# Two-layer transformer trunk with latent, sparse and stick-breaking attention

A Trainium2 kernel in Tile, and a series of changes to it. Each change is traced through the code, then its result is given.

The kernel runs two layers over 1024 tokens in two halves of 512. `weave` interleaves a dense generator (projections, feed-forward, gating) with an attention generator, and both emit work for the PE, ACT, DVE, POOL and the sync DMA queue. Attention is paced in numbered steps: each step emits PE work from `prod`, then loads from `load`, then evacuations from `post` for the following step, while `topk` runs in the background. Tiles share a few slots per tag, and DRAM scratch carries projections from the dense side to attention and `mix` back. Tile derives every semaphore from tile accesses, and the engines named in `MANUAL`, the PE and the DVE, also keep their written order.

## The kernel

This version passes the check below.

~~~python
import math
from contextlib import ExitStack
import concourse.bass as bass
import concourse.tile as tile
from concourse import mybir
from concourse._compat import with_exitstack
F32 = mybir.dt.float32
R = mybir.dt.float32r
BF = mybir.dt.bfloat16
I32 = mybir.dt.int32
AF = mybir.ActivationFunctionType
ALU = mybir.AluOpType
AX = mybir.AxisListType
T = 1024
D = 1024
DT = D // 128
NT = T // 128
DEPTH = 2
HALF = 512
F = 2816
FT = F // 128
FG = 4
PLE = 256
TOPK = 256
EPS = 1e-6
NEG = -1e30
BUCKETS = 32
MLA_H, DSA_H, SB_H, IDX_H = 6, 5, 5, 8
O_CQ, O_CKV, O_KR, O_DQ, O_DK, O_DV, O_IQ, O_IK, O_IW, O_SQ, O_SK, O_SV = (
    0, 384, 640, 672, 992, 1056, 1120, 1632, 1696, 1704, 2024, 2344)
D_IN = 2664
MIX_ORDER = (6, 7, 0, 1, 2, 3, 4, 5)
TC_ARGS = {"schedule_with_timeline_sim": True}
MANUAL = {mybir.EngineType.PE, mybir.EngineType.DVE}
TOPK_RATE = (0.8, 1.3)
BUBBLE = 14
LAG = (3, 3)
DENSE = {"in": 1272, "full": 2729, "last": 2123}
ATT = (256, 500)
TOPK_W = (51, 157)
def f32(ap):
    return ap.bitcast(F32)
def weave(main, side, main_total, side_total):
    credit, left, side_left = 0.0, float(main_total), float(side_total)
    live = True
    for w in main:
        if live:
            credit += w * side_left / max(left, 1.0)
            while credit > 0:
                v = next(side, -1)
                if v is None:
                    credit = 0.0
                elif v < 0:
                    live, credit = False, 0.0
                else:
                    credit -= v
                    side_left = max(side_left - v, 0.0)
        left -= w
    if live:
        for v in side:
            assert v is not None
@with_exitstack
def trunk(ctx: ExitStack, tc, x, p, w_in, attn_norm, mla_q_norm, mla_w_uq, mla_kv_norm, mla_w_ukv,
          rel_bias, w_o, ffn_norm, w_gate, w_up, w_down, ple_norm, w_ple_gate, w_ple_proj, final_norm,
          rope, buckets, swap, out):
    nc = tc.nc
    PE, ACT, DVE, POOL = nc.tensor, nc.scalar, nc.vector, nc.gpsimd
    def pool(name, bufs=1, **kw):
        return ctx.enter_context(tc.tile_pool(name=name, bufs=bufs, **kw))
    const = pool("const")
    wp = pool("wp", 2)
    dp = pool("dp", 2)
    ap = pool("ap", 1)
    sm = pool("sm", 4)
    PS = bass.MemoryType.PSUM
    psS, psT, psO, psD = pool("psS", 2, space=PS), pool("psT", 1, space=PS), pool("psO", 1, space=PS), pool("psD", 2, space=PS)
    dram = pool("dram", 1, space=bass.MemoryType.DRAM)
    def scratch(name, *shape):
        return dram.tile(list(shape), F32, name=name)
    def S_tile():
        return psS.tile([128, 2, HALF], F32, name="S")
    def T_tile():
        return psT.tile([128, HALF], F32, name="T")
    def D_tile():
        return psD.tile([128, HALF], F32, name="D")
    def act_tile(dt=R):
        return dp.tile([128, HALF], dt, name="act", bufs=25)
    def h_tile():
        return dp.tile([128, HALF], F32, name="h", bufs=8)
    def tmp_tile(dt=F32):
        return dp.tile([128, HALF], dt, name="tmp", bufs=4)
    def stage_tile():
        return dp.tile([128, HALF], F32, name="stg", bufs=3)
    def rr_tile():
        return dp.tile([128, HALF], F32, name="rr", bufs=2)
    done = {}
    def counted(g, name):
        done[name] = 0.0
        for w in g:
            done[name] += w or 0
            yield w
    identF = const.tile([128, 128], F32, name="identF")
    POOL.memset(identF, 0.0)
    POOL.affine_select(identF, identF, pattern=[[-1, 128]], compare_op=ALU.not_equal, fill=1.0,
                       base=0, channel_multiplier=1)
    identB = const.tile([128, 128], BF, name="identB")
    DVE.tensor_copy(identB, identF)
    flipF = const.tile([128, 128], F32, name="flipF")
    POOL.memset(flipF, 0.0)
    POOL.affine_select(flipF, flipF, pattern=[[1, 128]], compare_op=ALU.not_equal, fill=1.0,
                       base=-127, channel_multiplier=1)
    flipR = const.tile([128, 128], R, name="flipR")
    DVE.tensor_copy(flipR, flipF)
    maskF = const.tile([128, 128], F32, name="maskF")
    POOL.memset(maskF, 0.0)
    POOL.affine_select(maskF, maskF, pattern=[[-1, 128]], compare_op=ALU.is_ge, fill=NEG,
                       base=0, channel_multiplier=1)
    maskC = const.tile([128, 128], BF, name="maskC")
    DVE.tensor_copy(maskC, maskF)
    maskS = const.tile([128, 128], BF, name="maskS")
    POOL.memset(maskS, 0.0)
    POOL.affine_select(maskS, maskS, pattern=[[-1, 128]], compare_op=ALU.is_gt, fill=NEG,
                       base=0, channel_multiplier=1)
    ones = const.tile([128, 1], F32, name="ones")
    DVE.memset(ones, 1.0)
    zeros = const.tile([128, 128], F32, name="zeros")
    DVE.memset(zeros, 0.0)
    s_q = const.tile([128, 1], F32, name="s_q")
    DVE.memset(s_q, 0.125)
    s_qk = const.tile([128, 1], F32, name="s_qk")
    DVE.memset(s_qk, 1.0)
    DVE.memset(s_qk[:64], 0.125)
    swp = const.tile([104, 128], F32, name="swp")
    def load_x(half):
        xt = []
        for t in range(4):
            r = slice((half * 4 + t) * 128, (half * 4 + t + 1) * 128)
            pair = []
            for c in range(2):
                a = act_tile(F32)
                nc.sync.dma_start(a, x[0, r, c * HALF:(c + 1) * HALF])
                pair.append(a)
            xt.append(pair)
        return xt
    xt = load_x(0)
    gains = {}
    GR = 3 * DEPTH * DT + DT + DEPTH * 5
    gall = const.tile([128, GR], F32, name="gall")
    gtmp = tmp_tile()
    r = 0
    for nm, src, k in (("attn", attn_norm, DT), ("ffn", ffn_norm, DT), ("ple", ple_norm, DT),
                       ("q", mla_q_norm, 3), ("kv", mla_kv_norm, 2)):
        n = DEPTH * k
        nc.sync.dma_start(gtmp[r:r + n, :128], src.rearrange("l (t p) -> (l t) p", p=128))
        for i in range(DEPTH):
            gains[nm, i] = gall[:, r + i * k:r + (i + 1) * k]
        r += n
    nc.sync.dma_start(gtmp[r:r + DT, :128], final_norm.rearrange("(t p) -> t p", p=128))
    gains["final"] = gall[:, r:r + DT]
    ps = D_tile()
    PE.transpose(ps[:, :GR], gtmp[:GR, :128], identF[:GR, :GR])
    DVE.tensor_copy(gall, ps[:, :GR])
    def split_w(raw, shape):
        hi = wp.tile(shape, R, name="wh")
        lo = wp.tile(shape, R, name="wl")
        ACT.copy(hi, raw)
        POOL.tensor_tensor(lo, raw, f32(hi), op=ALU.subtract)
        return hi, lo
    def load_cols(segs, kt):
        w = sum(s.shape[1] for s in segs)
        raw = wp.tile([128, kt, w], F32, name="wr", bufs=3)
        c = 0
        for s in segs:
            nc.sync.dma_start(raw[:, :, c:c + s.shape[1]], s.rearrange("(k p) m -> p k m", p=128))
            c += s.shape[1]
        return split_w(raw, [128, kt, w])
    later = []
    def gemm(ps, w, act, kt, m0=0, m=128, first=True, last=True):
        wh, wl = w
        for k in range(kt):
            ah, al = act[k]
            a, b = wh[:, k, m0:m0 + m], wl[:, k, m0:m0 + m]
            PE.matmul(ps, a, ah, start=first and k == 0, stop=False)
            PE.matmul(ps, a, al, start=False, stop=False)
            PE.matmul(ps, b, ah, start=False, stop=last and k == kt - 1)
            yield 3
            if k == 3:
                flush()
    def flush():
        while later:
            later.pop(0)()
    def split(src, hi, lo):
        ACT.copy(hi, src)
        DVE.tensor_sub(lo, src, f32(hi))
    def rstd_of(acc, width, scale=1.0):
        ps = D_tile()
        for t in range(4):
            PE.matmul(ps[:, t:t + 1], acc[:, t * 128:(t + 1) * 128], ones, start=True, stop=True)
        ms = sm.tile([128, 4], F32, name="ms")
        DVE.tensor_scalar(ms, ps[:, :4], 1.0 / width, EPS, op0=ALU.mult, op1=ALU.add)
        y = sm.tile([128, 4], F32, name="rstd")
        a = sm.tile([128, 4], F32, name="rtmp")
        DVE.tensor_scalar(a.bitcast(I32), ms.bitcast(I32), 1, None, op0=ALU.logical_shift_right)
        DVE.tensor_scalar(y.bitcast(I32), a.bitcast(I32), -1.0, float(0x5f3759df), op0=ALU.mult, op1=ALU.add)
        for _ in range(3):
            DVE.tensor_mul(a, y, y)
            DVE.scalar_tensor_tensor(a, a, -0.5, ms, op0=ALU.mult, op1=ALU.mult)
            DVE.scalar_tensor_tensor(y, a, 1.5, y, op0=ALU.add, op1=ALU.mult)
        if scale != 1.0:
            DVE.tensor_scalar(y, y, scale, None, op0=ALU.mult)
        return y
    def replicate(r):
        ps = D_tile()
        for t in range(4):
            PE.transpose(ps[:, t * 128:(t + 1) * 128], r[:, t:t + 1].to_broadcast([128, 128]), identF)
        return ps
    class Norm:
        def __init__(self, n):
            self.n, self.acc, self.src = n, rr_tile(), []
        def tile(self, src):
            if not self.src:
                ACT.activation(self.acc, src, AF.Square)
            else:
                sq = tmp_tile()
                ACT.activation(sq, src, AF.Square)
                POOL.tensor_tensor(self.acc, self.acc, sq, op=ALU.add)
            self.src.append(src)
        def rstd(self, scale=1.0):
            return rstd_of(self.acc, 128 * self.n, scale)
        def split(self, gain, res):
            flush()
            yield BUBBLE
            r = self.rstd()
            yield BUBBLE
            ps = replicate(r)
            rr = rr_tile()
            ACT.copy(rr, ps)
            for d, s in enumerate(self.src):
                y = tmp_tile()
                DVE.scalar_tensor_tensor(y, s, gain[:, d:d + 1], rr, op0=ALU.mult, op1=ALU.mult)
                hi, lo = act_tile(), act_tile()
                split(y, hi, lo)
                res.append((hi, lo))
            yield BUBBLE
    h_d = {i: scratch(f"h{i}", DT, 128, HALF) for i in range(2)}
    sc = {}
    for L in range(DEPTH):
        for i in range(2):
            k = (L, i)
            sc["iq", k] = [scratch(f"iq{L}{i}{j}", 128, HALF) for j in range(4)]
            sc["dq", k] = [scratch(f"dq{L}{i}{j}", 128, HALF) for j in range(3)]
            sc["dk", k] = scratch(f"dk{L}{i}", 64, HALF)
            sc["kr", k] = scratch(f"kr{L}{i}", 32, HALF)
            sc["sb", k] = [scratch(f"sb{L}{i}{j}", 128, HALF) for j in range(SB_H)]
            sc["v", k] = [scratch(f"v{L}{i}{j}", 128, 2, 4, 64) for j in range(3)]
            sc["mq", k] = [scratch(f"mq{L}{i}{j}", 128, HALF) for j in range(MLA_H)]
            sc["mk", k] = [scratch(f"mk{L}{i}{j}", 128, HALF) for j in range(3)]
            sc["mv", k] = [scratch(f"mv{L}{i}{j}", 128, 2, 4, 64) for j in range(3)]
            sc["mix", k] = [scratch(f"mix{L}{i}{j}", 128, HALF) for j in range(DT)]
            sc["iw", k] = const.tile([128, 4, 8], F32, name=f"iw{L}{i}")
    tb_d = scratch("tb", DSA_H, 384)
    stored = set()
    def store(dst, src, *key):
        nc.sync.dma_start(dst, src)
        stored.add(key)
    def values(X, dst, *key):
        ps = D_tile()
        for t in range(4):
            PE.transpose(ps[:, t * 128:(t + 1) * 128], X[:, t * 128:(t + 1) * 128], identF)
        v = stage_tile()
        ACT.copy(v.rearrange("p (h t c) -> p t h c", h=2, t=4), ps.rearrange("p (t h c) -> p t h c", h=2, t=4))
        store(dst, v.rearrange("p (h t c) -> p h t c", h=2, t=4), *key)
    def in_projection(L, half, norm):
        k = (L, half)
        hn = []
        yield from norm.split(gains["attn", L], hn)
        for d in range(DT):
            nc.sync.dma_start(h_d[half][d], norm.src[d])
        def proj(X, cols, scale=None, to=None, m=128):
            w = load_cols([w_in[L, :, a:b] for a, b in cols], DT)
            ps = D_tile()
            yield from gemm(ps[:m], w, hn, DT, m=m)
            if scale is None:
                ACT.copy(X[:m], ps[:m])
            else:
                ACT.activation(X[:m], ps[:m], AF.Copy, scale=scale)
            if to is not None:
                kind, j = to
                store(sc[kind, k][j], X, kind, k, j)
        yield from proj(stage_tile(), [(O_DQ + 256, O_DQ + 320), (O_IK, O_IK + 64)], s_qk, ("dq", 2))
        X = tmp_tile()
        yield from proj(X, [(O_DK, O_DK + 64), (O_KR, O_KR + 32), (O_IW, O_IW + 8)], m=104)
        store(sc["dk", k], X[:64], "dk", k)
        def rotated_keys(X=X):
            ps = D_tile()
            PE.matmul(ps, swp, X[:104], start=True, stop=True)
            cs = tmp_tile()
            nc.sync.dma_start(cs, rope[:, half * HALF:(half + 1) * HALF])
            kr = tmp_tile()
            DVE.tensor_mul(kr[64:96], ps[96:128], cs[96:128])
            DVE.tensor_mul(cs[64:96], X[64:96], cs[64:96])
            DVE.tensor_add(kr[64:96], kr[64:96], cs[64:96])
            store(sc["kr", k], kr[64:96], "kr", k)
            ps = D_tile()
            for t in range(4):
                PE.transpose(ps[:, t * 104:(t + 1) * 104], X[:104, t * 128:(t + 1) * 128], identF[:104, :104])
            DVE.tensor_scalar(sc["iw", k], ps[:, :416].rearrange("p (t c) -> p t c", t=4)[:, :, 96:104],
                              IDX_H ** -0.5, None, op0=ALU.mult)
            stored.add(("iw", k))
        later.append(rotated_keys)
        for j in range(4):
            yield from proj(stage_tile(), [(O_IQ + 128 * j, O_IQ + 128 * j + 128)], s_q, ("iq", j))
        vcols = [(O_DV, O_DV + 64)] + [(O_SV + 64 * j, O_SV + 64 * j + 64) for j in range(SB_H)]
        for j in range(SB_H):
            if j % 2 == 0:
                X = stage_tile()
                yield from proj(X, vcols[j:j + 2])
                later.append(lambda X=X, j=j: values(X, sc["v", k][j // 2], "v", k, j // 2))
            yield from proj(stage_tile(), [(O_SQ + 64 * j, O_SQ + 64 * j + 64), (O_SK + 64 * j, O_SK + 64 * j + 64)],
                            s_qk, ("sb", j))
        nq, nkv = Norm(3), Norm(2)
        for j in range(2):
            X = h_tile()
            yield from proj(X, [(O_CKV + 128 * j, O_CKV + 128 * j + 128)])
            nkv.tile(X)
        for j in range(3):
            X = h_tile()
            yield from proj(X, [(O_CQ + 128 * j, O_CQ + 128 * j + 128)])
            nq.tile(X)
        ckn, cqn = [], []
        more = [([(O_DQ + 128 * j, O_DQ + 128 * j + 128)], s_q, ("dq", j)) for j in range(2)]
        for _ in nkv.split(gains["kv", L], ckn):
            if more:
                yield from proj(stage_tile(), *more.pop(0))
        for j in range(3):
            hi, lo = act_tile(), act_tile()
            g = gains["q", L][:, j:j + 1]
            ACT.activation(hi, nq.src[j], AF.Copy, scale=g)
            DVE.scalar_tensor_tensor(lo, nq.src[j], g, f32(hi), op0=ALU.mult, op1=ALU.subtract)
            cqn.append((hi, lo))
        csr = rr_tile()
        nc.sync.dma_start(csr, rope[:, half * HALF:(half + 1) * HALF])
        rq = nq.rstd(96 ** -0.5)
        for j in range(3):
            for c0, kind in ((0, "mk"), (64, "mv")):
                w = load_cols([mla_w_ukv[L, :, (2 * j + i) * 128 + c0:(2 * j + i) * 128 + c0 + 64]
                               for i in range(2)], 2)
                ps = D_tile()
                yield from gemm(ps, w, ckn, 2)
                flush()
                X = stage_tile()
                ACT.copy(X, ps)
                if kind == "mk":
                    store(sc["mk", k][j], X, "mk", k, j)
                else:
                    later.append(lambda X=X, j=j: values(X, sc["mv", k][j], "mv", k, j))
        ps = replicate(rq)
        DVE.tensor_mul(csr, ps, csr)
        for hh in range(MLA_H):
            o = hh * 96
            w = load_cols([mla_w_uq[L, :, a:b] for a, b in
                           ((o, o + 96), (o + 80, o + 96), (o + 64, o + 80))], 3)
            ps = D_tile()
            yield from gemm(ps, w, cqn, 3)
            flush()
            X = stage_tile()
            DVE.tensor_mul(X, ps, csr)
            store(sc["mq", k][hh], X, "mq", k, hh)
    def layer_rest(L, half):
        k = (L, half)
        mix = []
        for j in MIX_ORDER:
            a = tmp_tile()
            assert ("mix", k, j) in stored
            nc.sync.dma_start(a, sc["mix", k][j])
            hi, lo = act_tile(), act_tile()
            split(a, hi, lo)
            mix.append((hi, lo))
        h = []
        norm = Norm(DT)
        for m in range(DT):
            hm = h_tile()
            nc.sync.dma_start(hm, h_d[half][m])
            wh, wl = load_cols([w_o[L, :, m * 128:(m + 1) * 128]], DT)
            ps = D_tile()
            for i, j in enumerate(MIX_ORDER):
                yield from gemm(ps, (wh[:, j:j + 1], wl[:, j:j + 1]), [mix[i]], 1, first=i == 0, last=i == DT - 1)
            DVE.tensor_add(hm, hm, ps)
            h.append(hm)
            norm.tile(hm)
        hn = []
        yield from norm.split(gains["ffn", L], hn)
        norm = Norm(DT)
        pT = []
        for g0 in range(0, FT, FG):
            fs = range(g0, min(g0 + FG, FT))
            act = []
            for f in fs:
                wg = load_cols([w_gate[L, :, f * 128:(f + 1) * 128]], DT)
                pg = D_tile()
                yield from gemm(pg, wg, hn, DT)
                t = tmp_tile()
                ACT.activation(t, pg, AF.Tanh, scale=0.5)
                DVE.scalar_tensor_tensor(t, t, 1.0, pg, op0=ALU.add, op1=ALU.mult)
                wu = load_cols([w_up[L, :, f * 128:(f + 1) * 128]], DT)
                pu = D_tile()
                yield from gemm(pu, wu, hn, DT)
                DVE.scalar_tensor_tensor(t, t, 0.5, pu, op0=ALU.mult, op1=ALU.mult)
                hi, lo = act_tile(), act_tile()
                split(t, hi, lo)
                act.append((hi, lo))
            if fs[-1] == FT - 1:
                pr = wp.tile([128, 4, PLE], F32, name="wr", bufs=3)
                nc.sync.dma_start(pr, p[L, 0, half * HALF:(half + 1) * HALF].rearrange("(t p) c -> p t c", p=128))
                for j in range(2):
                    ps = D_tile()
                    for t in range(4):
                        PE.transpose(ps[:, t * 128:(t + 1) * 128], pr[:, t, j * 128:(j + 1) * 128], identF)
                    hi, lo = act_tile(), act_tile()
                    split(ps, hi, lo)
                    pT.append((hi, lo))
            else:
                yield BUBBLE / 2
            for m in range(DT):
                if m % 2 == 0:
                    wd = load_cols([w_down[L, g0 * 128:(fs[-1] + 1) * 128, m * 128:(m + 2) * 128]], len(fs))
                ps = D_tile()
                yield from gemm(ps, wd, act, len(fs), m0=(m % 2) * 128)
                DVE.tensor_add(h[m], h[m], ps)
                if fs[-1] == FT - 1:
                    norm.tile(h[m])
        hn, pp = [], []
        for _ in norm.split(gains["ple", L], hn):
            while len(pp) < (3, 6, DT)[min(len(pp) // 3, 2)]:
                m = len(pp)
                if m % 4 == 0:
                    wj = load_cols([w_ple_proj[L, :, m * 128:(m + 4) * 128]], 2)
                ps = D_tile()
                yield from gemm(ps, wj, pT, 2, m0=(m % 4) * 128)
                e = act_tile(F32)
                ACT.copy(e, ps)
                pp.append(e)
        norm = Norm(DT)
        last = L == DEPTH - 1
        for m in range(DT):
            wg = load_cols([w_ple_gate[L, :, m * 128:(m + 1) * 128]], DT)
            pg = D_tile()
            yield from gemm(pg, wg, hn, DT)
            g = tmp_tile()
            ACT.activation(g, pg, AF.Tanh, scale=0.5)
            DVE.scalar_tensor_tensor(g, g, 1.0, pp[m], op0=ALU.add, op1=ALU.mult)
            DVE.scalar_tensor_tensor(h[m], g, 0.5, h[m], op0=ALU.mult, op1=ALU.add)
            norm.tile(h[m])
            if last:
                ACT.activation(h[m], h[m], AF.Copy, scale=gains["final"][:, m:m + 1])
        if not last:
            yield from in_projection(L + 1, half, norm)
            return
        yield BUBBLE
        r = norm.rstd()
        for t in range(4):
            for c in range(2):
                ps = D_tile()
                for d in range(4):
                    PE.transpose(ps[:, d * 128:(d + 1) * 128], h[c * 4 + d][:, t * 128:(t + 1) * 128], identF)
                o = act_tile(F32)
                if c:
                    ACT.activation(o, ps, AF.Copy, scale=r[:, t:t + 1])
                else:
                    DVE.tensor_scalar(o, ps, r[:, t:t + 1], None, op0=ALU.mult)
                tt = half * 4 + t
                nc.sync.dma_start(out[0, tt * 128:(tt + 1) * 128, c * HALF:(c + 1) * HALF], o)
                yield 2
    def attention(L, half):
        k = (L, half)
        nk = HALF * (half + 1)
        tiles = [4 * half + i for i in range(4)]
        itiles = [t for t in tiles if t >= 2]
        off, o = {}, 0
        for t in itiles:
            off[t] = o
            o += 128 * (t + 1)
        isc = ap.tile([128, 3328], F32, name="isc")
        def have(*keys):
            return all(key in stored for key in keys)
        def halves(kind, *j):
            return [(kind, (L, i), *j) for i in range(half + 1)]
        def fetch_k(srcs):
            raw = ap.tile([128, T], F32, name="kraw")
            for i in range(half + 1):
                for r0, s in srcs((L, i)):
                    nc.sync.dma_start(raw[r0:r0 + s.shape[0], i * HALF:(i + 1) * HALF], s)
            def f():
                kh, kl = ap.tile([128, T], R, name="kh"), ap.tile([128, T], R, name="kl")
                split(raw[:, :nk], kh[:, :nk], kl[:, :nk])
                return kh, kl
            return f
        def fetch_q(src):
            raw = ap.tile([128, HALF], F32, name="qraw")
            nc.sync.dma_start(raw[:64], src)
            nc.sync.dma_start(raw[64:], src)
            def f():
                qs = ap.tile([128, HALF], R, name="qh", bufs=2)
                ACT.copy(qs, raw)
                DVE.tensor_sub(qs[64:], raw[64:], f32(qs[64:]))
                return qs
            return f
        def fetch_v(kind, j, i2):
            raw = ap.tile([128, NT, 64], F32, name="vraw")
            n = 4 * (half + 1)
            for i in range(half + 1):
                nc.sync.dma_start(raw[:, 4 * i:4 * i + 4, :], sc[kind, (L, i)][j][:, i2])
            def f():
                V = ap.tile([128, NT, 128], R, name="V", bufs=2)
                split(raw[:, :n], V[:, :n, :64], V[:, :n, 64:])
                return V
            return f
        def scores(t, qs, ks, extra=None):
            n = 128 * (t + 1)
            w = max(n, 256)
            np_, w = (1, w) if w <= 512 else (2, w // 2)
            ql = (t % 4) * 128
            S = S_tile()
            for i in range(np_):
                mms = [(S[:, i, :w], a[:, ql:ql + 128], b[:, i * w:i * w + w]) for a, b in zip(qs, ks)]
                if i == np_ - 1 and extra is not None:
                    mms[1:1] = extra(t, S[:, i], n - i * w)
                for j, (o, a, b) in enumerate(mms):
                    PE.matmul(o, a, b, start=j == 0, stop=j == len(mms) - 1)
            if np_ == 1:
                return S[:, 0, :n], lambda a: a[:, :n], AX.X
            return S[:, :, :w], lambda a: a[:, :n].rearrange("p (a w) -> p a w", a=2), AX.XY
        def masked(mask):
            return lambda t, S, e: [(S[:, e - 128:e], identB, mask)]
        def P_tiles(name, bufs):
            if half:
                while True:
                    yield ap.tile([128, T], F32, name=name, bufs=bufs)
            a = ap.tile([128, 2, HALF], F32, name=name, bufs=bufs)
            yield a[:, 0]
            yield a[:, 1]
        class Chunk:
            def __init__(self, head, c, mix, row):
                self.head, self.c, self.mix, self.row = head, c, mix, row
                self.n = c + 1
                self.P, self.S, self.pt = [], [None, None], {}
            def scores(self, q):
                self.S[q] = scores(2 * self.c + q, *self.head.qk())
            def piece(self, jp):
                ps = self.ps = T_tile()
                for jj in range(2):
                    for q in range(2):
                        j, t = 2 * jp + jj, 2 * self.c + q
                        o = ps[:, jj * 256 + q * 128:jj * 256 + q * 128 + 128]
                        src = zeros if j > t else self.P[q][:, j * 128:(j + 1) * 128]
                        PE.transpose(o, src, identF)
            def post_piece(self, jp):
                pt = self.pt[jp] = ap.tile([128, 2, HALF], R, name="PT", bufs=2)
                ACT.copy(pt[:, 0], self.ps)
                DVE.tensor_sub(pt[:, 1], self.ps, f32(pt[:, 0]))
            def pv(self, jp):
                if jp == 0:
                    self.O = psO.tile([128, HALF], F32, name="O")
                pt = self.pt.pop(jp)
                for jj in range(2):
                    j = 2 * jp + jj
                    for s in range(2):
                        PE.matmul(self.O[:, :256], self.head.V[:, j, :], pt[:, s, jj * 256:(jj + 1) * 256],
                                  start=j == 0 and s == 0, stop=j == 2 * self.n - 1 and s == 1)
            def out(self):
                return self.mix()[self.row:self.row + 64, (self.c % 2) * 256:(self.c % 2) * 256 + 256]
            def folded(self, dst):
                o = sm.tile([64, 256], F32, name="o", bufs=2)
                ACT.copy(o, self.O[64:128, :256])
                DVE.tensor_add(dst if dst is not None else o, self.O[:64, :256], o)
                return o
        class Softmax(Chunk):
            def post_scores(self, q):
                t = 2 * self.c + q
                S, view, axis = self.S[q]
                if q == 0:
                    self.rs = sm.tile([128, 2], F32, name="rs")
                    self.tiles = P_tiles("P", 4)
                P = next(self.tiles)
                nm = sm.tile([128, 2], F32, name="nm")
                am = self.head.addmask
                if am is None or t < 2:
                    DVE.tensor_reduce(nm[:, 0:1], S, axis=axis, op=ALU.max, negate=True)
                    src = S
                else:
                    DVE.tensor_tensor_reduce(view(P), S, view(am(t)), 1.0, NEG, op0=ALU.add,
                                             op1=ALU.max, accum_out=nm[:, 1:2])
                    DVE.tensor_scalar(nm[:, 0:1], nm[:, 1:2], -1.0, None, op0=ALU.mult)
                    src = view(P)
                ACT.activation(view(P), src, AF.Exp, bias=nm[:, 0:1], accum_out=self.rs[:, q:q + 1])
                if q == 1:
                    DVE.reciprocal(self.rs, self.rs)
                self.P.append(P)
            def norm(self):
                for q in range(2):
                    PE.transpose(self.O[:64, 256 + q * 128:384 + q * 128],
                                 self.rs[:, q:q + 1].to_broadcast([128, 64]), identF)
            def finish(self):
                o = self.folded(None)
                DVE.tensor_mul(self.out(), o, self.O[:64, 256:])
        class Stick(Chunk):
            def post_scores(self, q):
                S, view, _ = self.S[q]
                n = 128 * (2 * self.c + q + 1)
                if q == 0:
                    self.tiles, self.atiles = P_tiles("P", 4), P_tiles("A", 2)
                P, A = next(self.tiles), next(self.atiles)
                ACT.activation(view(A), S, AF.Sigmoid, scale=-1.0)
                ACT.activation(view(P), S, AF.Sigmoid)
                DVE.tensor_tensor_scan(A[:, :n][:, ::-1], A[:, :n][:, ::-1],
                                       zeros[:, 0:1].to_broadcast([128, n]),
                                       initial=1.0, op0=ALU.mult, op1=ALU.add)
                POOL.tensor_tensor(P[:, :n - 1], P[:, :n - 1], A[:, 1:n], op=ALU.mult)
                self.P.append(P)
            def norm(self):
                pass
            def finish(self):
                self.folded(self.out())
        mixes = {}
        def mix_of(i):
            def f():
                j = i // 2
                if j not in mixes:
                    mixes[j] = ap.tile([128, HALF], F32, name="mix", bufs=3)
                return mixes[j]
            return f, (i % 2) * 64
        class Head:
            addmask = v = None
            def __init__(self, kind, i, done):
                self.kind, self.i, self.done = kind, i, done
                mix, row = mix_of(i)
                self.chunks = [kind.chunk(self, c, mix, row) for c in (2 * half, 2 * half + 1)]
            def fetch_values(self):
                if self.v is not None:
                    self.fv = fetch_v(*self.v)
            def split_values(self):
                if self.v is not None:
                    self.V = self.fv()
                elif self.i > MLA_H:
                    self.V = heads[heads.index(self) - 1].V
            def store(self):
                if self.done:
                    store(sc["mix", k][self.i // 2], mixes[self.i // 2], "mix", k, self.i // 2)
        class StickHead(Head):
            chunk = Stick
            def needs(self):
                j = self.i - MLA_H - DSA_H
                return halves("sb", j) + halves("v", (j + 1) // 2)
            def fetch(self):
                j = self.i - MLA_H - DSA_H
                self.v = "v", (j + 1) // 2, (j + 1) % 2
                self.f = (fetch_q(sc["sb", k][j][:64]),
                          fetch_k(lambda kk: [(0, sc["sb", kk][j][64:]), (64, sc["sb", kk][j][64:])]))
            def split(self):
                self.q, self.k = (f() for f in self.f)
            def qk(self):
                return (self.q, self.q), self.k, masked(maskS)
        class LatentHead(Head):
            chunk = Softmax
            def needs(self):
                i = self.i
                return [("mq", k, i)] + halves("mk", i // 2) + halves("kr") + halves("mv", i // 2)
            def fetch(self):
                i, r = self.i, (self.i % 2) * 64
                self.raw = ap.tile([128, HALF], F32, name="qraw")
                nc.sync.dma_start(self.raw, sc["mq", k][i])
                self.v = "mv", i // 2, i % 2
                self.f = fetch_k(lambda kk: [(0, sc["mk", kk][i // 2][r:r + 64]), (64, sc["kr", kk]),
                                             (96, sc["kr", kk])])
            def split(self):
                qh = ap.tile([128, HALF], R, name="qh", bufs=2)
                ql = ap.tile([128, HALF], R, name="ql")
                split(self.raw, qh, ql)
                kh, kl = self.f()
                self.q, self.k = (qh, qh, ql), (kh, kl, kh)
            def qk(self):
                return self.q, self.k, masked(maskC)
        class SparseHead(Head):
            chunk = Softmax
            def addmask(self, t):
                return isc[:, off[t]:off[t] + 128 * (t + 1)]
            def needs(self):
                return [("dq", k, j) for j in range(3)] + halves("dk") + halves("v", 0)
            def fetch(self):
                j = self.i - MLA_H
                r = (j % 2) * 64
                if j == 0:
                    self.v = "v", 0, 0
                    SparseHead.f = fetch_k(lambda kk: [(0, sc["dk", kk]), (64, sc["dk", kk])])
                self.fq = fetch_q(sc["dq", k][j // 2][r:r + 64])
                self.traw = ap.tile([128, 256], F32, name="traw")
                src = tb_d[j]
                nc.sync.dma_start(self.traw, bass.AP(tensor=src.tensor, offset=src.offset, ap=[[1, 128], [1, 256]]))
            def split(self):
                if self.i == MLA_H:
                    SparseHead.k = SparseHead.f()
                self.q = self.fq()
                self.tb = ap.tile([128, 2, 256], R, name="tb", bufs=2)
                split(self.traw, self.tb[:, 0], self.tb[:, 1])
            def bias(self, t, S, e):
                if t == 0:
                    return [(S[:, :128], flipR, self.tb[:, s, 128:]) for s in range(2)]
                return [(S[:, e - 256:e], flipR, self.tb[:, s, :]) for s in range(2)]
            def qk(self):
                return (self.q, self.q), self.k, self.bias
        def indexer():
            while not have(*halves("dq", 2)):
                yield None
            kh, kl = fetch_k(lambda kk: [(0, sc["dq", kk][2][64:]), (64, sc["dq", kk][2][64:])])()
            def accumulate(hh, t, S, view):
                n = 128 * (t + 1)
                rl = ap.tile([128, T], F32, name="P", bufs=4)
                ACT.activation(view(rl), S, AF.Relu)
                acc = isc[:, off[t]:off[t] + n]
                w = sc["iw", k][:, t % 4, hh:hh + 1]
                if hh == 0:
                    DVE.tensor_scalar(acc, rl[:, :n], w, None, op0=ALU.mult)
                else:
                    DVE.scalar_tensor_tensor(acc, rl[:, :n], w, acc, op0=ALU.mult, op1=ALU.add)
                if hh == IDX_H - 1:
                    DVE.tensor_add(acc[:, n - 128:], acc[:, n - 128:], maskF)
            def load(hh):
                r0 = (hh % 2) * 64
                return fetch_q(sc["iq", k][hh // 2][r0:r0 + 64])
            while not have(("iq", k, 0), ("iw", k)):
                yield None
            nxt = load(0)
            for hh in range(IDX_H):
                qs = nxt()
                while hh + 1 < IDX_H and not have(("iq", k, (hh + 1) // 2)):
                    yield None
                for i, t in enumerate(itiles):
                    S, view, _ = scores(t, (qs, qs), (kh, kl))
                    accumulate(hh, t, S, view)
                    if i == 0 and hh + 1 < IDX_H:
                        nxt = load(hh + 1)
                    yield 0.5 + (t + 1) * 0.5
        def topk():
            ni = len(itiles)
            def small(name, dt):
                return sm.tile([128, 4], dt, name=name, bufs=1)[:, :ni]
            cnt, key, xm, cand, inc = small("cnt", F32), small("key", I32), small("xm", I32), small("cand", I32), small("inc", I32)
            junk = ap.tile([128, T], mybir.dt.uint8, name="junk")
            def count(c, op):
                for i, t in enumerate(itiles):
                    n = 128 * (t + 1)
                    DVE.tensor_scalar(junk[:, :n], isc[:, off[t]:off[t] + n], c[:, i:i + 1], None,
                                      op0=op, op1=ALU.add, accum_out=cnt[:, i:i + 1])
                    yield 0.13 + n / 960
            DVE.memset(cand, 0)
            yield from count(cand.bitcast(F32), ALU.is_ge)
            DVE.tensor_scalar(inc, cnt, float(TOPK), None, op0=ALU.is_ge)
            DVE.tensor_scalar(inc, inc, -1.0, None, op0=ALU.mult)
            DVE.tensor_scalar(xm, inc, -1, None, op0=ALU.bitwise_xor)
            DVE.memset(key, 0)
            for b in range(30, -1, -1):
                DVE.scalar_tensor_tensor(cand, key, 1 << b, xm, op0=ALU.bitwise_or, op1=ALU.bitwise_xor)
                yield from count(cand.bitcast(F32), ALU.is_ge)
                DVE.tensor_scalar(inc, cnt, float(TOPK), float(1 << b), op0=ALU.is_ge, op1=ALU.mult)
                DVE.tensor_tensor(key, key, inc, op=ALU.bitwise_or)
                yield 0.2
            DVE.tensor_tensor(cand, key, xm, op=ALU.bitwise_xor)
            thr = cand.bitcast(F32)
            yield from count(thr, ALU.is_gt)
            DVE.tensor_scalar(cnt, cnt, -1.0, float(TOPK), op0=ALU.mult, op1=ALU.add)
            for i, t in enumerate(itiles):
                n = 128 * (t + 1)
                s = isc[:, off[t]:off[t] + n]
                c = slice(i, i + 1)
                eq, cum = (ap.tile([128, T], F32, name="A", bufs=2) for _ in range(2))
                DVE.tensor_scalar(eq[:, :n], s, thr[:, c], None, op0=ALU.is_equal)
                DVE.tensor_tensor_scan(cum[:, :n], ones.to_broadcast([128, n]), eq[:, :n], initial=0.0,
                                       op0=ALU.mult, op1=ALU.add)
                yield 2.5 * n / 960
                DVE.scalar_tensor_tensor(eq[:, :n], cum[:, :n], cnt[:, c], eq[:, :n], op0=ALU.is_le, op1=ALU.mult)
                DVE.scalar_tensor_tensor(eq[:, :n], s, thr[:, c], eq[:, :n], op0=ALU.is_gt, op1=ALU.add)
                DVE.tensor_scalar(s, eq[:, :n], -NEG, NEG, op0=ALU.mult, op1=ALU.add)
                yield 2.5 * n / 960
        yield from indexer()
        heads = [StickHead(StickHead, MLA_H + DSA_H + j, j % 2 == 0 and j > 0) for j in range(SB_H)]
        heads += [LatentHead(LatentHead, j, j % 2 == 1) for j in range(MLA_H)]
        heads += [SparseHead(SparseHead, MLA_H + j, j % 2 == 1 or j == DSA_H - 1) for j in range(DSA_H)]
        post, prod = {}, {}
        def at(d, step, f, *a):
            d.setdefault(step, []).append((f, a))
        load, first_sparse, nb = {}, None, 3 + 4 * half
        s0 = LAG[half] + 2
        for hd in heads:
            for ci, ch in enumerate(hd.chunks):
                lag = LAG[half]
                if ci == 0:
                    at(load, s0 - lag - 2, hd.fetch)
                    at(load, s0 - lag - 1, hd.split)
                    at(load, s0 - 3, hd.fetch_values)
                    at(load, s0 - 1, hd.split_values)
                    if hd.kind is SparseHead and first_sparse is None:
                        first_sparse = s0 - lag + 1
                for q in range(2):
                    at(prod, s0 - lag + q, ch.scores, q)
                    at(post, s0 - lag + q + 1, ch.post_scores, q)
                for jp in range(ch.n):
                    at(prod, s0 + jp, ch.piece, jp)
                    at(post, s0 + jp + 1, ch.post_piece, jp)
                    at(prod, s0 + jp + 1, ch.pv, jp)
                at(prod, s0 + ch.n, ch.norm)
                at(post, s0 + ch.n + 1, ch.finish)
                if ci == 1:
                    at(post, s0 + ch.n + 1, hd.store)
                s0 += ch.n
        order = {"finish": 0, "store": 1, "post_piece": 2, "post_scores": 3, "pv": 4, "norm": 5, "piece": 6, "scores": 7}
        background = counted(topk(), f"topk{half}")
        tk = TOPK_W[half] / max(first_sparse - 1, 1)
        credit = 0.0
        for step in range(s0 + 3):
            w = 0.5
            for f, a in sorted(prod.get(step, []), key=lambda fa: order[fa[0].__name__]):
                f(*a)
                w += 1.0
            for f, a in load.get(step, []):
                while f.__name__ == "fetch" and not have(*f.__self__.needs()):
                    yield None
                f(*a)
            if step + 1 == first_sparse:
                for _ in background:
                    pass
            for f, a in sorted(post.get(step + 1, []), key=lambda fa: order[fa[0].__name__]):
                f(*a)
            credit += tk * (TOPK_RATE[0] if step < SB_H * nb else TOPK_RATE[1])
            while credit > 0:
                credit -= next(background, 1e9)
            yield w
    def to_features(xt, half):
        h = []
        norm = Norm(DT)
        for d in range(DT):
            ps = D_tile()
            for t in range(4):
                PE.transpose(ps[:, t * 128:(t + 1) * 128], xt[t][d // 4][:, (d % 4) * 128:(d % 4 + 1) * 128], identF)
            hd = h_tile()
            if d % 2:
                ACT.copy(hd, ps)
            else:
                DVE.tensor_copy(hd, ps)
            h.append(hd)
            norm.tile(hd)
        return norm
    nc.sync.dma_start(swp, swap[:104])
    ctx.enter_context(tc.manual_schedule(engines=MANUAL))
    norm = to_features(xt, 0)
    bk = act_tile(F32)
    nc.sync.dma_start(bk[:33, :384], buckets)
    rb = const.tile([33, DSA_H], F32, name="rb")
    DVE.memset(rb[32:33], NEG)
    nc.sync.dma_start(rb[:32], rel_bias)
    ps = D_tile()
    PE.matmul(ps[:DSA_H, :384], rb, bk[:33, :384], start=True, stop=True)
    bv = tmp_tile()
    DVE.tensor_copy(bv[:DSA_H, :384], ps[:DSA_H, :384])
    nc.sync.dma_start(tb_d, bv[:DSA_H, :384])
    def first():
        yield from in_projection(0, 0, norm)
        second = to_features(load_x(1), 1)
        yield from in_projection(0, 1, second)
    parts = ((first, (), 0, 0, "in"), (layer_rest, (0, 0), 0, 1, "full"), (layer_rest, (0, 1), 1, 0, "full"),
             (layer_rest, (1, 0), 1, 1, "last"))
    for f, a, L, half, name in parts:
        weave(counted(f(*a), name), counted(attention(L, half), f"a{half}"), DENSE[name], ATT[half])
    for _ in layer_rest(1, 1):
        pass
    trunk.done = done
_INS = ['x', 'p', 'w_in', 'attn_norm', 'mla_q_norm', 'mla_w_uq', 'mla_kv_norm', 'mla_w_ukv', 'rel_bias', 'w_o',
        'ffn_norm', 'w_gate', 'w_up', 'w_down', 'ple_norm', 'w_ple_gate', 'w_ple_proj', 'final_norm']
_OUTS = [((1, T, D), 'float32')]
def _constants():
    import numpy as np
    half = 16
    inv = np.float32(10000.0) ** (-np.arange(half, dtype=np.float32) / np.float32(half))
    ang = (np.arange(T, dtype=np.float32)[None, :] * inv[:, None]).astype(np.float32)
    cos, sin = np.cos(ang), np.sin(ang)
    rope = np.ones((128, T), np.float32)
    rope[64:80], rope[80:96], rope[96:112], rope[112:128] = cos, cos, -sin, sin
    b = np.zeros((BUCKETS + 1, 384), np.float32)
    for i in range(383):
        d = 255 - i
        if d < 0:
            b[BUCKETS, i] = 1.0
            continue
        k = d if d < BUCKETS // 2 else min(BUCKETS - 1, BUCKETS // 2 + int(
            math.log(d / (BUCKETS // 2)) / math.log(128 / (BUCKETS // 2)) * (BUCKETS - BUCKETS // 2)))
        b[k, i] += 1.0
        b[BUCKETS - 1, i] -= 1.0
    s = np.zeros((128, 128), np.float32)
    for j in range(32):
        s[64 + (j + 16) % 32, 96 + j] = 1.0
    return {"rope": rope, "buckets": b, "swap": s}
def kernel(**inputs):
    import numpy as _np
    import concourse.bacc as _bacc
    import concourse.tile as _tile
    from concourse import mybir as _mybir
    from concourse.bass_utils import run_bass_kernel_spmd as _run
    nc = _bacc.Bacc("TRN2", target_bir_lowering=False, num_devices=1)
    arrays, args = {}, []
    given = {n: inputs[n] for n in _INS} | _constants()
    for name, a in given.items():
        a = _np.ascontiguousarray(a)
        arrays[f"in_{name}_dram"] = a
        args.append(nc.dram_tensor(f"in_{name}_dram", a.shape, _mybir.dt.from_np(a.dtype), kind="ExternalInput").ap())
    for i, (shape, dtype) in enumerate(_OUTS):
        dt = _mybir.dt.from_np(_np.dtype(dtype))
        args.append(nc.dram_tensor(f"out_{i}_dram", shape, dt, kind="ExternalOutput").ap())
    with _tile.TileContext(nc) as tc:
        trunk(tc, *args)
    r = _run(nc, [arrays], core_ids=[0])
    got = tuple(r.results[0][f"out_{i}_dram"] for i in range(len(_OUTS)))
    return got[0]
~~~

## The check

Each version is built for the chip and then run in the instruction-level simulator with its race detector on. The run must end, and the outputs must be finite and agree with the reference within bounds. A version can fail by a data race (a PSUM bank conflict among them), a semaphore race, a deadlock, NaN or inf, wrong values, a read of memory that it has not written, or a refusal by the build. The simulator fills memory that was never written with NaN and refuses most reads of bytes that still belong to an earlier tile. Tile gives a tile its slot at its first write; tiles of one tag take their slots in the order in which the code first writes them, while other ready work may be reordered; a deadlock over slots is found when the kernel is built.

## Change 1, to the kernel above

~~~diff
--- before.py
+++ after.py
@@ -31,7 +31,7 @@
 D_IN = 2664
 MIX_ORDER = (6, 7, 0, 1, 2, 3, 4, 5)
 TC_ARGS = {"schedule_with_timeline_sim": True}
-MANUAL = {mybir.EngineType.PE, mybir.EngineType.DVE}
+MANUAL = {mybir.EngineType.PE}
 TOPK_RATE = (0.8, 1.3)
 BUBBLE = 14
 LAG = (3, 3)
~~~

The change takes the DVE out of MANUAL, so that only the PE keeps its written order and Tile orders the DVE's instructions. Two things are to be checked: whether slots of shared tags such as act, tmp, P and A can always be freed for the next tile while the PE's order is fixed, and whether topk's in-place updates of isc, key and cand keep their order through tracked dependencies.

`act` has 25 slots and written order needs 24 at most: sixteen `hn` beside eight feed-forward tiles or eight `pp`. `tmp` has four, and `rotated_keys` needs three. `P` has four; in half 1 a chunk's second tile meets its own first and two of the chunk before. `A` has two. A `Stick` chunk is done with its tile before the next is written, and `eq` and `cum` follow 33 `count` passes: at the last `Stick` step the credit is under 20 against 39 in half 0, and 54 against 131 in half 1.

The earliest unplaced line therefore always has its inputs, its PE predecessors and a slot. Every wait points backwards in the text, so none closes a circle.

`count` reads `isc` and `cand` and writes `cnt`; `inc` reads `cnt`, `key` reads `inc`, the next `cand` reads `key`. `bitcast` views the same tile, so each access is tracked. The rewrite of `s` reads `eq`, whose comparisons read `s` first, and `for _ in background:` emits it before the sparse heads' reads.

Verdict: it passes the check.

Result: the version passed the check.

## Change 2, on top of change 1

~~~diff
--- before.py
+++ after.py
@@ -1,5 +1,5 @@
 import math
-from contextlib import ExitStack
+from contextlib import ExitStack, contextmanager
 import concourse.bass as bass
 import concourse.tile as tile
 from concourse import mybir
@@ -34,6 +34,7 @@
 MANUAL = {mybir.EngineType.PE}
 TOPK_RATE = (0.8, 1.3)
 BUBBLE = 14
+AHEAD, EVAC, BEHIND = -3000, -1000, 1000
 LAG = (3, 3)
 DENSE = {"in": 1272, "full": 2729, "last": 2123}
 ATT = (256, 500)
@@ -189,6 +190,12 @@
     def flush():
         while later:
             later.pop(0)()
+    @contextmanager
+    def priority(by):
+        was = tc.cur_priority
+        tc.cur_priority = max(was + by, 0)
+        yield
+        tc.cur_priority = was + max(tc.cur_priority - max(was + by, 0), 0)
     def split(src, hi, lo):
         ACT.copy(hi, src)
         DVE.tensor_sub(lo, src, f32(hi))
@@ -221,9 +228,11 @@
             if not self.src:
                 ACT.activation(self.acc, src, AF.Square)
             else:
-                sq = tmp_tile()
-                ACT.activation(sq, src, AF.Square)
-                POOL.tensor_tensor(self.acc, self.acc, sq, op=ALU.add)
+                late = len(self.src) >= self.n - 2
+                with priority(AHEAD if late else 0):
+                    sq = tmp_tile()
+                    ACT.activation(sq, src, AF.Square)
+                    (DVE if late else POOL).tensor_tensor(self.acc, self.acc, sq, op=ALU.add)
             self.src.append(src)
         def rstd(self, scale=1.0):
             return rstd_of(self.acc, 128 * self.n, scale)
@@ -831,8 +840,9 @@
             for f, a in sorted(post.get(step + 1, []), key=lambda fa: order[fa[0].__name__]):
                 f(*a)
             credit += tk * (TOPK_RATE[0] if step < SB_H * nb else TOPK_RATE[1])
-            while credit > 0:
-                credit -= next(background, 1e9)
+            with priority(BEHIND):
+                while credit > 0:
+                    credit -= next(background, 1e9)
             yield w
     def to_features(xt, half):
         h = []
@@ -914,7 +924,7 @@
     for i, (shape, dtype) in enumerate(_OUTS):
         dt = _mybir.dt.from_np(_np.dtype(dtype))
         args.append(nc.dram_tensor(f"out_{i}_dram", shape, dt, kind="ExternalOutput").ap())
-    with _tile.TileContext(nc) as tc:
+    with _tile.TileContext(nc, **TC_ARGS) as tc:
         trunk(tc, *args)
     r = _run(nc, [arrays], core_ids=[0])
     got = tuple(r.results[0][f"out_{i}_dram"] for i in range(len(_OUTS)))
~~~

The change adds a priority helper, moves the additions of the late squares of Norm.tile to the DVE at raised priority, lowers the priority of the paced topk steps and passes TC_ARGS to TileContext. Two things are to be checked: whether tmp and A tiles written at shifted priority obtain slots without a circular wait, and whether self.acc is complete, across POOL and DVE additions, before rstd_of reads it.

Tiles of one tag are first written in code order, whatever `tc.cur_priority` holds. When `norm.tile` writes `sq`, no other `tmp` tile awaits an access: `t` ended in `split`, and `g` was consumed on the lines before, so one of four slots is in use. `eq` and `cum` fill both `A` slots only after 33 `count` passes. The last `Stick` tiles of half 0 are emitted in step 16, with credit under 20 against 39 for those passes; in half 1 it is 54 against 131.

`topk` reads `isc` and its own small tiles, and no PE result beyond the indexer's, so `BEHIND` delays it without making it wait on later PE work. Both blocks contain no `yield` of their own generator, so the priority is restored.

For eight tiles `late` starts at length 6: POOL adds five squares and the DVE the last two. Each addition reads and writes `self.acc`, which chains them across engines. The four matmuls in `rstd_of` read `acc` later in the text and wait for the end of that chain. Priority only chooses among ready instructions.

Verdict: it passes the check.

Result: the version passed the check.

## Change 3, to the kernel above

~~~diff
--- before.py
+++ after.py
@@ -669,14 +669,14 @@
                 i, r = self.i, (self.i % 2) * 64
                 self.raw = ap.tile([128, HALF], F32, name="qraw")
                 nc.sync.dma_start(self.raw, sc["mq", k][i])
-                self.v = "mv", i // 2, i % 2
-                self.f = fetch_k(lambda kk: [(0, sc["mk", kk][i // 2][r:r + 64]), (64, sc["kr", kk]),
-                                             (96, sc["kr", kk])])
+                self.f = (fetch_k(lambda kk: [(0, sc["mk", kk][i // 2][r:r + 64]), (64, sc["kr", kk]),
+                                              (96, sc["kr", kk])]),
+                          fetch_v("mv", i // 2, i % 2))
             def split(self):
                 qh = ap.tile([128, HALF], R, name="qh", bufs=2)
                 ql = ap.tile([128, HALF], R, name="ql")
                 split(self.raw, qh, ql)
-                kh, kl = self.f()
+                (kh, kl), self.V = (f() for f in self.f)
                 self.q, self.k = (qh, qh, ql), (kh, kl, kh)
             def qk(self):
                 return self.q, self.k, masked(maskC)
~~~

The change makes LatentHead fetch its values in fetch and split them in split, in place of the later fetch_values and split_values steps. Two things are to be checked: whether each V slot claimed in split can be released by an earlier head's pv under the written PE and DVE order, and whether vraw's single slot passes from the last StickHead to the first LatentHead without a circular wait.

In half 0 a head takes three steps and `s0` starts at 5. Head 4, the last StickHead, has `s0` = 17 and runs `split_values` at step 16. Head 5, the first LatentHead, has `s0` = 20 and now claims a `V` in `split` at 20 - 3 - 1 = 16, right after. `V` has two slots, held there by heads 3 and 4. Head 3's second chunk has `s0` = 15, so its last `pv` stands at step 17.

That `pv` reads `pt[:, 1]`, which `post_piece` writes with a DVE subtraction from `post[17]`, emitted in step 16 after the loads. In the DVE's written order it stands behind head 5's `DVE.tensor_sub(lo, src, f32(hi))`, which needs `ACT.copy(hi, src)` into the third `V`. The copy waits for head 3's slot, the slot for `pv`, `pv` for `post_piece`, and `post_piece` for head 5's subtraction.

Head 5's `vraw` load at step 15 waits only for head 4's split, which uses the slot head 2 left at step 14. That hand-over is one-way; the `V` circle has no exit.

Verdict: it deadlocks.

Result: the version deadlocked.

~~~text
DeadlockException: Deadlock detected!
Tile traw_3712 (needed by I-3713, InstDMACopy from kernel.py::698) is waiting for a slot of tag 'traw' (without tag= or offset=, a tile's tag is its name) of pool 'ap' (bufs=1); all of that tag's slots are held by traw_3522.
Tile V_2213 (needed by I-2214, InstTensorCopy from kernel.py::193) is waiting for a slot of tag 'V' (without tag= or offset=, a tile's tag is its name) of pool 'ap' (bufs=2); all of that tag's slots are held by V_1696, V_2202.
Tile D_2264 (needed by I-2265, InstMatmult from kernel.py::183) is waiting for a slot of tag 'D' (without tag= or offset=, a tile's tag is its name) of pool 'psD' (bufs=2); all of that tag's slots are held by D_2181, D_2243.
[cut]
~~~

## Change 4, to the kernel above

~~~diff
--- before.py
+++ after.py
@@ -635,14 +635,6 @@
                 self.kind, self.i, self.done = kind, i, done
                 mix, row = mix_of(i)
                 self.chunks = [kind.chunk(self, c, mix, row) for c in (2 * half, 2 * half + 1)]
-            def fetch_values(self):
-                if self.v is not None:
-                    self.fv = fetch_v(*self.v)
-            def split_values(self):
-                if self.v is not None:
-                    self.V = self.fv()
-                elif self.i > MLA_H:
-                    self.V = heads[heads.index(self) - 1].V
             def store(self):
                 if self.done:
                     store(sc["mix", k][self.i // 2], mixes[self.i // 2], "mix", k, self.i // 2)
@@ -653,11 +645,11 @@
                 return halves("sb", j) + halves("v", (j + 1) // 2)
             def fetch(self):
                 j = self.i - MLA_H - DSA_H
-                self.v = "v", (j + 1) // 2, (j + 1) % 2
                 self.f = (fetch_q(sc["sb", k][j][:64]),
-                          fetch_k(lambda kk: [(0, sc["sb", kk][j][64:]), (64, sc["sb", kk][j][64:])]))
+                          fetch_k(lambda kk: [(0, sc["sb", kk][j][64:]), (64, sc["sb", kk][j][64:])]),
+                          fetch_v("v", (j + 1) // 2, (j + 1) % 2))
             def split(self):
-                self.q, self.k = (f() for f in self.f)
+                self.q, self.k, self.V = (f() for f in self.f)
             def qk(self):
                 return (self.q, self.q), self.k, masked(maskS)
         class LatentHead(Head):
@@ -669,14 +661,14 @@
                 i, r = self.i, (self.i % 2) * 64
                 self.raw = ap.tile([128, HALF], F32, name="qraw")
                 nc.sync.dma_start(self.raw, sc["mq", k][i])
-                self.v = "mv", i // 2, i % 2
-                self.f = fetch_k(lambda kk: [(0, sc["mk", kk][i // 2][r:r + 64]), (64, sc["kr", kk]),
-                                             (96, sc["kr", kk])])
+                self.f = (fetch_k(lambda kk: [(0, sc["mk", kk][i // 2][r:r + 64]), (64, sc["kr", kk]),
+                                              (96, sc["kr", kk])]),
+                          fetch_v("mv", i // 2, i % 2))
             def split(self):
                 qh = ap.tile([128, HALF], R, name="qh", bufs=2)
                 ql = ap.tile([128, HALF], R, name="ql")
                 split(self.raw, qh, ql)
-                kh, kl = self.f()
+                (kh, kl), self.V = (f() for f in self.f)
                 self.q, self.k = (qh, qh, ql), (kh, kl, kh)
             def qk(self):
                 return self.q, self.k, masked(maskC)
@@ -690,15 +682,14 @@
                 j = self.i - MLA_H
                 r = (j % 2) * 64
                 if j == 0:
-                    self.v = "v", 0, 0
-                    SparseHead.f = fetch_k(lambda kk: [(0, sc["dk", kk]), (64, sc["dk", kk])])
+                    SparseHead.f = (fetch_k(lambda kk: [(0, sc["dk", kk]), (64, sc["dk", kk])]), fetch_v("v", 0, 0))
                 self.fq = fetch_q(sc["dq", k][j // 2][r:r + 64])
                 self.traw = ap.tile([128, 256], F32, name="traw")
                 src = tb_d[j]
                 nc.sync.dma_start(self.traw, bass.AP(tensor=src.tensor, offset=src.offset, ap=[[1, 128], [1, 256]]))
             def split(self):
                 if self.i == MLA_H:
-                    SparseHead.k = SparseHead.f()
+                    SparseHead.k, SparseHead.V = (f() for f in SparseHead.f)
                 self.q = self.fq()
                 self.tb = ap.tile([128, 2, 256], R, name="tb", bufs=2)
                 split(self.traw, self.tb[:, 0], self.tb[:, 1])
@@ -788,16 +779,14 @@
         post, prod = {}, {}
         def at(d, step, f, *a):
             d.setdefault(step, []).append((f, a))
-        load, first_sparse, nb = {}, None, 3 + 4 * half
-        s0 = LAG[half] + 2
+        fetches, splits, first_sparse, nb = {}, {}, None, 3 + 4 * half
+        s0 = 4
         for hd in heads:
             for ci, ch in enumerate(hd.chunks):
                 lag = LAG[half]
                 if ci == 0:
-                    at(load, s0 - lag - 2, hd.fetch)
-                    at(load, s0 - lag - 1, hd.split)
-                    at(load, s0 - 3, hd.fetch_values)
-                    at(load, s0 - 1, hd.split_values)
+                    fetches.setdefault(max(s0 - lag - 4, 0), []).append(hd)
+                    splits.setdefault(max(s0 - lag - 1, 0), []).append(hd)
                     if hd.kind is SparseHead and first_sparse is None:
                         first_sparse = s0 - lag + 1
                 for q in range(2):
@@ -821,10 +810,12 @@
             for f, a in sorted(prod.get(step, []), key=lambda fa: order[fa[0].__name__]):
                 f(*a)
                 w += 1.0
-            for f, a in load.get(step, []):
-                while f.__name__ == "fetch" and not have(*f.__self__.needs()):
+            for hd in fetches.get(step, []):
+                while not have(*hd.needs()):
                     yield None
-                f(*a)
+                hd.fetch()
+            for hd in splits.get(step, []):
+                hd.split()
             if step + 1 == first_sparse:
                 for _ in background:
                     pass
~~~

The change removes fetch_values and split_values, gives every head's value load to fetch and split, starts s0 at 4 and fetches earlier. Two things are to be checked: whether kraw, qraw, vraw and traw, one slot each, can be handed on when a fetch precedes the previous head's split, and whether V's two slots cover all heads live at a split under the written PE and DVE order.

With `s0` = 4 + 3h in half 0, head h is fetched at step max(3h - 3, 0) and split at step 3h. In step 6 the fetch of head 3 is written before the split of head 2. Its DMAs wait until that split has read `qraw`, `kraw` and `vraw`, but the split reads nothing of head 3, and the sync queue is not in `MANUAL`. `traw` is handed on in the same direction. None of these single slots closes a circle by itself.

`V` is claimed at steps 0, 3 and 6 by heads 0, 1 and 2, with two slots. Head 0's second chunk has `s0` = 5, so its last `pv` stands at step 7.

That `pv` reads `pt[:, 1]` from `post_piece`, whose DVE subtraction is in `post[7]`, emitted in step 6 after the splits. The DVE keeps written order, so it stands behind head 2's `DVE.tensor_sub(lo, src, f32(hi))` for `V`. That one needs `ACT.copy(hi, src)`, the copy needs head 0's slot, the slot needs the `pv`, and the `pv` needs the subtraction queued behind. The circle is closed.

Verdict: it deadlocks.

Result: the version deadlocked.

~~~text
DeadlockException: Deadlock detected!
Tile traw_3616 (needed by I-3617, InstDMACopy from kernel.py::689) is waiting for a slot of tag 'traw' (without tag= or offset=, a tile's tag is its name) of pool 'ap' (bufs=1); all of that tag's slots are held by traw_3423.
Tile V_1340 (needed by I-1341, InstTensorCopy from kernel.py::193) is waiting for a slot of tag 'V' (without tag= or offset=, a tile's tag is its name) of pool 'ap' (bufs=2); all of that tag's slots are held by V_1054, V_1154.
Tile kh_1542 (needed by I-1544, InstTensorCopy from kernel.py::193) is waiting for a slot of tag 'kh' (without tag= or offset=, a tile's tag is its name) of pool 'ap' (bufs=1); all of that tag's slots are held by kh_1336.
[cut]
~~~

## Change 5, on top of change 2

~~~diff
--- before.py
+++ after.py
@@ -239,17 +239,17 @@
         def split(self, gain, res):
             flush()
             yield BUBBLE
-            r = self.rstd()
+            with priority(AHEAD):
+                r = self.rstd()
             yield BUBBLE
             ps = replicate(r)
-            rr = rr_tile()
-            ACT.copy(rr, ps)
-            for d, s in enumerate(self.src):
-                y = tmp_tile()
-                DVE.scalar_tensor_tensor(y, s, gain[:, d:d + 1], rr, op0=ALU.mult, op1=ALU.mult)
-                hi, lo = act_tile(), act_tile()
-                split(y, hi, lo)
-                res.append((hi, lo))
+            with priority(AHEAD):
+                for d, s in enumerate(self.src):
+                    y = tmp_tile()
+                    DVE.scalar_tensor_tensor(y, s, gain[:, d:d + 1], ps, op0=ALU.mult, op1=ALU.mult)
+                    hi, lo = act_tile(), act_tile()
+                    split(y, hi, lo)
+                    res.append((hi, lo))
             yield BUBBLE
     h_d = {i: scratch(f"h{i}", DT, 128, HALF) for i in range(2)}
     sc = {}
@@ -394,7 +394,8 @@
             ps = D_tile()
             for i, j in enumerate(MIX_ORDER):
                 yield from gemm(ps, (wh[:, j:j + 1], wl[:, j:j + 1]), [mix[i]], 1, first=i == 0, last=i == DT - 1)
-            DVE.tensor_add(hm, hm, ps)
+            with priority(EVAC):
+                DVE.tensor_add(hm, hm, ps)
             h.append(hm)
             norm.tile(hm)
         hn = []
@@ -409,12 +410,14 @@
                 pg = D_tile()
                 yield from gemm(pg, wg, hn, DT)
                 t = tmp_tile()
-                ACT.activation(t, pg, AF.Tanh, scale=0.5)
-                DVE.scalar_tensor_tensor(t, t, 1.0, pg, op0=ALU.add, op1=ALU.mult)
+                with priority(EVAC):
+                    ACT.activation(t, pg, AF.Tanh, scale=0.5)
+                    DVE.scalar_tensor_tensor(t, t, 1.0, pg, op0=ALU.add, op1=ALU.mult)
                 wu = load_cols([w_up[L, :, f * 128:(f + 1) * 128]], DT)
                 pu = D_tile()
                 yield from gemm(pu, wu, hn, DT)
-                DVE.scalar_tensor_tensor(t, t, 0.5, pu, op0=ALU.mult, op1=ALU.mult)
+                with priority(EVAC):
+                    DVE.scalar_tensor_tensor(t, t, 0.5, pu, op0=ALU.mult, op1=ALU.mult)
                 hi, lo = act_tile(), act_tile()
                 split(t, hi, lo)
                 act.append((hi, lo))
@@ -435,7 +438,8 @@
                     wd = load_cols([w_down[L, g0 * 128:(fs[-1] + 1) * 128, m * 128:(m + 2) * 128]], len(fs))
                 ps = D_tile()
                 yield from gemm(ps, wd, act, len(fs), m0=(m % 2) * 128)
-                DVE.tensor_add(h[m], h[m], ps)
+                with priority(EVAC):
+                    DVE.tensor_add(h[m], h[m], ps)
                 if fs[-1] == FT - 1:
                     norm.tile(h[m])
         hn, pp = [], []
~~~

The change makes Norm.split read the replicated rstd from PSUM instead of an rr copy, and raises the priority of that work and of several PSUM evacuations. Two things are to be checked: whether the psD slot held by ps through the whole loop is freed without a wait that depends on later PE work, and whether raised-priority tmp and act tiles obtain their slots in code order without deadlock.

`replicate` fills `ps` with four transposes, and from there to the last `DVE.scalar_tensor_tensor(y, s, gain[:, d:d + 1], ps, op0=ALU.mult, op1=ALU.mult)` there is no `yield` and no other `D_tile()`. The tile of `rstd_of` was done once `ms` was written, so `ps` holds one of two `psD` slots. Its two or eight readers need, beside `ps`, only `s`, `gain` and slots that earlier lines release. `s` lies in SBUF, so each has one PSUM tensor input, which the Trainium skill's PSUM page allows.

`y` is dead after each pass, and in the feed-forward neither `t` nor `sq` meets another live `tmp`. For `act`, the limit `(3, 6, DT)[min(len(pp) // 3, 2)]` is evaluated anew each time, so all eight `pp` are emitted in the first yield and `pT` is finished before the loop. Eight `pp` and sixteen `hn` make 24 of 25.

A feed-forward group also reaches 16 + 8 = 24. Priority does not change the order within a tag, so the earliest unplaced line always finds its slot and no wait turns forward.

Verdict: it passes the check.

Result: the version passed the check.

## Change 6, on top of change 2

~~~diff
--- before.py
+++ after.py
@@ -228,11 +228,9 @@
             if not self.src:
                 ACT.activation(self.acc, src, AF.Square)
             else:
-                late = len(self.src) >= self.n - 2
-                with priority(AHEAD if late else 0):
-                    sq = tmp_tile()
-                    ACT.activation(sq, src, AF.Square)
-                    (DVE if late else POOL).tensor_tensor(self.acc, self.acc, sq, op=ALU.add)
+                sq = tmp_tile()
+                ACT.activation(sq, src, AF.Square)
+                POOL.tensor_tensor(self.acc, self.acc, sq, op=ALU.add)
             self.src.append(src)
         def rstd(self, scale=1.0):
             return rstd_of(self.acc, 128 * self.n, scale)
@@ -409,12 +407,14 @@
                 pg = D_tile()
                 yield from gemm(pg, wg, hn, DT)
                 t = tmp_tile()
-                ACT.activation(t, pg, AF.Tanh, scale=0.5)
-                DVE.scalar_tensor_tensor(t, t, 1.0, pg, op0=ALU.add, op1=ALU.mult)
+                with priority(EVAC):
+                    ACT.activation(t, pg, AF.Tanh, scale=0.5)
+                    DVE.scalar_tensor_tensor(t, t, 1.0, pg, op0=ALU.add, op1=ALU.mult)
                 wu = load_cols([w_up[L, :, f * 128:(f + 1) * 128]], DT)
                 pu = D_tile()
                 yield from gemm(pu, wu, hn, DT)
-                DVE.scalar_tensor_tensor(t, t, 0.5, pu, op0=ALU.mult, op1=ALU.mult)
+                with priority(EVAC):
+                    DVE.scalar_tensor_tensor(t, t, 0.5, pu, op0=ALU.mult, op1=ALU.mult)
                 hi, lo = act_tile(), act_tile()
                 split(t, hi, lo)
                 act.append((hi, lo))
@@ -435,7 +435,8 @@
                     wd = load_cols([w_down[L, g0 * 128:(fs[-1] + 1) * 128, m * 128:(m + 2) * 128]], len(fs))
                 ps = D_tile()
                 yield from gemm(ps, wd, act, len(fs), m0=(m % 2) * 128)
-                DVE.tensor_add(h[m], h[m], ps)
+                with priority(EVAC):
+                    DVE.tensor_add(h[m], h[m], ps)
                 if fs[-1] == FT - 1:
                     norm.tile(h[m])
         hn, pp = [], []
~~~

The change returns the additions of all of Norm.tile's later squares to POOL at ordinary priority and raises the priority of the feed-forward activations and the w_down additions. Two things are to be checked: whether tmp tiles first written under EVAC obtain slots without a circular wait against other tmp users, and whether norm.tile reads each h[m] only after its last raised-priority addition.

In the feed-forward, `t` is first written by the Tanh under `EVAC` and last read by `split(t, hi, lo)`. Between them stands the `wu` gemm, whose `yield` lets attention run, but attention takes its SBUF tiles from `ap` and `sm`, never `tmp`. The `mix` copies and the squares of the `w_o` loop ended earlier, and in the feed-forward `sq` is written only in the last group, after its `t` tiles are finished. One of four `tmp` slots is live at each first write.

Tag order is code order under any priority. The PE work that `t` waits for, `pg` and `pu`, precedes its readers in the text, so no `tmp` wait points at later work.

With `FT` = 22 and `FG` = 4 there are six groups, so each `h[m]` receives six additions. Each one reads and writes `h[m]`, which chains them. `norm.tile(h[m])` stands under `if fs[-1] == FT - 1:` after the sixth, so its Square has a tracked read of that result. The POOL additions likewise chain on `self.acc`, and `rstd_of` reads it after them. `EVAC` moves ready instructions forward, never past an input.

Verdict: it passes the check.

Result: the version passed the check.

## Change 7, on top of change 2

~~~diff
--- before.py
+++ after.py
@@ -239,17 +239,17 @@
         def split(self, gain, res):
             flush()
             yield BUBBLE
-            r = self.rstd()
+            with priority(AHEAD):
+                r = self.rstd()
             yield BUBBLE
             ps = replicate(r)
-            rr = rr_tile()
-            ACT.copy(rr, ps)
-            for d, s in enumerate(self.src):
-                y = tmp_tile()
-                DVE.scalar_tensor_tensor(y, s, gain[:, d:d + 1], rr, op0=ALU.mult, op1=ALU.mult)
-                hi, lo = act_tile(), act_tile()
-                split(y, hi, lo)
-                res.append((hi, lo))
+            with priority(AHEAD):
+                for d, s in enumerate(self.src):
+                    y = tmp_tile()
+                    DVE.scalar_tensor_tensor(y, s, gain[:, d:d + 1], ps, op0=ALU.mult, op1=ALU.mult)
+                    hi, lo = act_tile(), act_tile()
+                    split(y, hi, lo)
+                    res.append((hi, lo))
             yield BUBBLE
     h_d = {i: scratch(f"h{i}", DT, 128, HALF) for i in range(2)}
     sc = {}
@@ -394,7 +394,8 @@
             ps = D_tile()
             for i, j in enumerate(MIX_ORDER):
                 yield from gemm(ps, (wh[:, j:j + 1], wl[:, j:j + 1]), [mix[i]], 1, first=i == 0, last=i == DT - 1)
-            DVE.tensor_add(hm, hm, ps)
+            with priority(EVAC):
+                DVE.tensor_add(hm, hm, ps)
             h.append(hm)
             norm.tile(hm)
         hn = []
@@ -409,12 +410,14 @@
                 pg = D_tile()
                 yield from gemm(pg, wg, hn, DT)
                 t = tmp_tile()
-                ACT.activation(t, pg, AF.Tanh, scale=0.5)
-                DVE.scalar_tensor_tensor(t, t, 1.0, pg, op0=ALU.add, op1=ALU.mult)
+                with priority(EVAC):
+                    ACT.activation(t, pg, AF.Tanh, scale=0.5)
+                    DVE.scalar_tensor_tensor(t, t, 1.0, pg, op0=ALU.add, op1=ALU.mult)
                 wu = load_cols([w_up[L, :, f * 128:(f + 1) * 128]], DT)
                 pu = D_tile()
                 yield from gemm(pu, wu, hn, DT)
-                DVE.scalar_tensor_tensor(t, t, 0.5, pu, op0=ALU.mult, op1=ALU.mult)
+                with priority(EVAC):
+                    DVE.scalar_tensor_tensor(t, t, 0.5, pu, op0=ALU.mult, op1=ALU.mult)
                 hi, lo = act_tile(), act_tile()
                 split(t, hi, lo)
                 act.append((hi, lo))
@@ -435,7 +438,8 @@
                     wd = load_cols([w_down[L, g0 * 128:(fs[-1] + 1) * 128, m * 128:(m + 2) * 128]], len(fs))
                 ps = D_tile()
                 yield from gemm(ps, wd, act, len(fs), m0=(m % 2) * 128)
-                DVE.tensor_add(h[m], h[m], ps)
+                with priority(EVAC):
+                    DVE.tensor_add(h[m], h[m], ps)
                 if fs[-1] == FT - 1:
                     norm.tile(h[m])
         hn, pp = [], []
@@ -924,7 +928,7 @@
     for i, (shape, dtype) in enumerate(_OUTS):
         dt = _mybir.dt.from_np(_np.dtype(dtype))
         args.append(nc.dram_tensor(f"out_{i}_dram", shape, dt, kind="ExternalOutput").ap())
-    with _tile.TileContext(nc, **TC_ARGS) as tc:
+    with _tile.TileContext(nc) as tc:
         trunk(tc, *args)
     r = _run(nc, [arrays], core_ids=[0])
     got = tuple(r.results[0][f"out_{i}_dram"] for i in range(len(_OUTS)))
~~~

The change makes Norm.split read the replicated rstd straight from PSUM, raises the priority of that work and several evacuations, and drops TC_ARGS from TileContext. Two things are to be checked: whether raised-priority tmp and act tiles obtain slots in code order without deadlock under the default scheduling, and whether the psD slot held by ps is freed without depending on later PE work.

Without `**TC_ARGS` the scheduler may choose differently among ready instructions, but the dependencies, the PE's written order and the code order within a tag stay. `y` is written and consumed within one pass of the loop, and `t` is the only live `tmp` around a `wu` gemm, so four slots suffice. `act` reaches 24 of 25: sixteen `hn` with eight tiles of a group. At the `ple` split it is sixteen with eight `pp`, since the `while` emits all eight in the first yield and ends `pT`.

The earliest unplaced line always has its inputs and a slot, so some instruction can be placed under any choice among the ready ones.

`ps` in `split` is written by four transposes of `replicate`. Until its last DVE reader there is no `yield` and no new `D_tile()`. Those readers need `s`, `gain` and slots freed by earlier lines. The slot is released by lines that precede the next PE tile in the text, and later PE work is not among them.

Verdict: it passes the check.

Result: the version passed the check.
